# A change to a kernel

A Trainium2 kernel in raw Bass. Each change is traced through the code before it is run; then its result is given, and at the end why.

## The inputs

From the reference program:

~~~python
D_MODEL = 1024
BATCH = 1
SEQ = 512
DEPTH = 1
GRID_W = 64
CTX_LEN = 256
N_HEADS = 8
QK_NOPE_DIM = 64
QK_ROPE_DIM = 32
V_HEAD_DIM = 64
Q_LORA_RANK = 384
KV_LORA_RANK = 256
ROPE_THETA = 10000.0
CONV_DIM = 512
CONV_WIDTH = 3
D_FF = 2816
Q_BLOCK = 128
EPS = 1e-6
ATTN_DIM = N_HEADS * V_HEAD_DIM
KV_END = KV_LORA_RANK
KR_END = KV_END + QK_ROPE_DIM
Q_END = KR_END + Q_LORA_RANK
CX_END = Q_END + CONV_DIM
CB_END = CX_END + CONV_DIM
CC_END = CB_END + CONV_DIM
GA_END = CC_END + D_MODEL
GC_END = GA_END + D_MODEL
IN_COLS = GC_END
kernel_name = 'hybrid_mla_shortconv_convffn_dit_block'
_drawn_inputs = setup_inputs
def setup_inputs(seed: int = 0) -> dict:
    key = jax.random.key(seed)
    ks = jax.random.split(key, 24)
    L, D = DEPTH, D_MODEL
    def nrm(k, shape, fan_in, gain=1.0):
        return jax.random.normal(k, shape, jnp.float32) * (gain * fan_in ** -0.5)
    def norm_gain(k, shape):
        return 1.0 + 0.05 * jax.random.normal(k, shape, jnp.float32)
    def bias(k, shape):
        return 0.02 * jax.random.normal(k, shape, jnp.float32)
    return {
        'x': jax.random.normal(ks[0], (BATCH, SEQ, D), jnp.float32),
        'c': jax.random.normal(ks[1], (BATCH, D), jnp.float32),
        'ctx': jax.random.normal(ks[2], (BATCH, CTX_LEN, D), jnp.float32),
        'c_ctx': jax.random.normal(ks[3], (D,), jnp.float32),
        'w_ada': nrm(ks[4], (L, D, 6 * D), D, 0.5),
        'b_ada': bias(ks[5], (L, 6 * D)),
        'norm1_g': norm_gain(ks[6], (L, D)),
        'w_in': nrm(ks[7], (L, D, IN_COLS), D),
        'q_norm_g': norm_gain(ks[8], (L, Q_LORA_RANK)),
        'kv_norm_g': norm_gain(ks[9], (L, KV_LORA_RANK)),
        'w_uq': nrm(ks[10], (L, Q_LORA_RANK, N_HEADS * (QK_NOPE_DIM + QK_ROPE_DIM)), Q_LORA_RANK),
        'w_ukv': nrm(ks[11], (L, KV_LORA_RANK, N_HEADS * (QK_NOPE_DIM + V_HEAD_DIM)), KV_LORA_RANK),
        'conv_w': nrm(ks[12], (L, CONV_WIDTH, CONV_DIM), CONV_WIDTH),
        'conv_b': bias(ks[13], (L, CONV_DIM)),
        'w_attn_out': nrm(ks[14], (L, ATTN_DIM, D), ATTN_DIM),
        'w_conv_out': nrm(ks[15], (L, CONV_DIM, D), CONV_DIM),
        'w_o': nrm(ks[16], (L, D, D), D),
        'norm2_g': norm_gain(ks[17], (L, D)),
        'w_up': nrm(ks[18], (L, D, 2 * D_FF), D),
        'ffn_conv_w': nrm(ks[19], (L, CONV_WIDTH, 2 * D_FF), CONV_WIDTH),
        'ffn_conv_b': bias(ks[20], (L, 2 * D_FF)),
        'w_down': nrm(ks[21], (L, D_FF, D), D_FF),
        'final_g': norm_gain(ks[22], (D,)),
    }
def setup_inputs(seed=0):
    import zlib
    import numpy as np
    out = dict(_drawn_inputs(seed))
    spreads = {}
    factors = {'ctx': 8.0,
     'c_ctx': 4.159,
     'norm1_g': 3.045,
     'q_norm_g': 8.0,
     'kv_norm_g': 8.0,
     'w_uq': 4.16,
     'conv_b': 26.147,
     'norm2_g': 3.579,
     'ffn_conv_b': 8.0}
    for name, (base, spread) in spreads.items():
        noise = np.random.default_rng([zlib.crc32(name.encode()), seed]).standard_normal(out[name].shape)
        drawn = base * np.exp(spread * noise) if base else spread * noise
        out[name] = __import__('jax').numpy.asarray(drawn.astype(out[name].dtype))
    for name, factor in factors.items():
        out[name] = (out[name] * factor).astype(out[name].dtype)
    return out
~~~

## The kernel

This version passes the check below. Parts that the changes do not touch are left out, as marked.

~~~python
from contextlib import ExitStack
import numpy as np
import concourse.bass as bass
from concourse import mybir
F32 = mybir.dt.float32
F32R = mybir.dt.float32r
ACT = mybir.ActivationFunctionType
ALU = mybir.AluOpType
AX = mybir.AxisListType
P = 128
D = 1024
T = 512
C = 256
K = T + C
GRID_W = 64
HEADS = 8
NOPE, ROPE, VDIM = 64, 32, 64
QK = NOPE + ROPE
QR, KVR = 384, 256
CONV = 512
FF = 2816
# ... lines 22 to 30 left out
DT = D // P
QT, KVT, CT, FT = QR // P, KVR // P, CONV // P, FF // P
TT, CTT, KT = T // P, C // P, K // P
SCALE = float(QK) ** -0.5
SLOTS = 4
UNIT = 1024
BANK = 512
R_C, R_CC, R_BADA, R_N1, R_N2, R_FG = 0, 8, 16, 64, 72, 80
R_QG = 88
R_KVG = R_QG + QT
R_CB = R_KVG + KVT
R_CW = R_CB + CT
R_END0 = R_CW + 3 * CT
R_FW = P
R_FB = R_FW + 6 * FT
R_END = R_FB + 2 * FT
U_ADA = 0
U_Q = U_ADA + 2 * DT
U_KV = U_Q + QT
U_KR = U_KV + KVT
U_UQ = U_KR + 1
U_V = U_UQ + HEADS // 2
U_N = U_V + 1
U_CONV = U_N + 1
# ... lines 55 to 60 left out
def build(nc, x, c, ctx, c_ctx, w_ada, b_ada, norm1_g, w_in, q_norm_g, kv_norm_g, w_uq, w_ukv, conv_w,
# ... lines 62 to 64 left out
    with stack:
        def sem(name):
            return stack.enter_context(nc.semaphore(name))
        def sb(name, shape, dt=F32, scope=stack):
            return scope.enter_context(nc.sbuf_tensor(name, shape, dt))
# ... lines 70 to 74 left out
        work = sb("work", [P, 6, T])
        tab = sb("tab", [P, T])
        ident = sb("ident", [P, P])
        ones = sb("ones", [P, P])
        eps = sb("eps", [P, 1])
        prm = sb("prm", [P, R_END])
# ... lines 81 to 83 left out
        cvec = sb("cvec", [P, DT, 2])
        small = sb("small", [P, 32])
        early = ExitStack()
        xt = sb("xt", [P, KT, D], scope=early)
# ... lines 88 to 90 left out
        chi = sb("chi", [P, DT, C], F32R, scope=early)
        clo = sb("clo", [P, DT, C], F32R, scope=early)
        xnT = sb("xnT", [P, DT, K], scope=early)
        ht = sb("ht", [P, 2, K], scope=early)
        early.close()
        att = ExitStack()
        qhi = sb("qhi", [P, HEADS, T], F32R, scope=att)
        qlo = sb("qlo", [P, HEADS, T], F32R, scope=att)
# ... lines 99 to 105 stand in the diff
        ptlo = sb("ptlo", [P, KT, T], F32R, scope=att)
        ckhi = sb("ckhi", [P, KVT, K], F32R, scope=att)
        cklo = sb("cklo", [P, KVT, K], F32R, scope=att)
        khi = sb("khi", [P, 2, K], F32R, scope=att)
        klo = sb("klo", [P, 2, K], F32R, scope=att)
        vs = sb("vs", [P, KT, HEADS, 2 * VDIM], F32R, scope=att)
        pr = ExitStack()
        ckraw = sb("ckraw", [P, KVT, K], scope=pr)
# ... lines 114 to 142 left out
        ps = stack.enter_context(nc.psum_tensor("ps", [P, 8, BANK], F32))
        def wide(bank):
            return ps[:, bank:bank + 2, :].rearrange("p b n -> p (b n)")[:, 0:K]
        raw_loaded = [sem(f"raw_loaded{s}") for s in range(SLOTS)]
        w_hi, w_lo, w_used = sem("w_hi"), sem("w_lo"), sem("w_used")
        S = {}
        def s(name):
            if name not in S:
                S[name] = sem(name)
            return S[name]
        def wait(e, semaphore, value):
            if not (isinstance(value, int) and value <= 0):
                e.wait_ge(semaphore, value)
# ... lines 156 to 170 left out
        def column_tile(slot, w, c0, kt=DT):
# ... lines 172 to 183 left out
        def plain(t, slot, n=UNIT):
# ... lines 185 to 199 left out
        def split_hi(act, u, slot):
            arrived(act, u, slot)
            wait(act, w_used, u - SLOTS + 1)
            rv, hv, _ = views(u, slot)
            for n, (r, h) in enumerate(zip(rv, hv)):
                ins = nc.scalar.activation(h, r, ACT.Copy)
            ins.then_inc(w_hi, 1)
        def split_lo(e, u, slot, engine=None):
            e.wait_ge(w_hi, u + 1)
            rv, hv, lv = views(u, slot)
            for r, h, l in zip(rv, hv, lv):
                ins = (engine or nc.gpsimd).tensor_tensor(out=l, in0=r, in1=h.bitcast(F32), op=ALU.subtract)
            ins.then_inc(w_lo, 1)
# ... lines 213 to 219 left out
        def keys_ready(e, pair, part):
            if (pair, part) == (HEADS // 2 - 1, 1):
                used(e, U_N)
            else:
                e.wait_ge(s("k_ps"), 2 * pair + part + 1)
        flat = work[:].rearrange("p a n -> p (a n)")
        sqk = [flat[:, m * K:(m + 1) * K] for m in range(2)]
        def qval(h):
            return (work[:, 3, :], qtmp[:])[h % 2]
        def probs(g):
            if g % 3 < 2:
                return prob[:, g % 3, :]
            return flat[:, 2 * T:2 * T + K]
        kraw = flat[:, 2 * T + K:2 * T + 2 * K]
        def neg_max(g):
            return small[:, 14 + g % 4:15 + g % 4]
# ... lines 236 to 243 stand in the diff
            pe.matmul(o, l[0], r[0], start=start, stop=False)
            pe.matmul(o, l[0], r[1], start=False, stop=False)
            return pe.matmul(o, l[1], r[0], start=False, stop=stop)
        def project(pe, o, slot, hi, lo, kt=DT, k0=0, start=True, stop=True):
            for k in range(kt):
                last = mm3(pe, o, (tile_of(whi, slot, k0 + k), tile_of(wlo, slot, k0 + k)),
                           (hi[:, k, :], lo[:, k, :]), start and k == 0, stop and k == kt - 1)
            return last
        def x3_add(dve, d):
            dve.wait_ge(s("x3_sq"), d + 1)
            if d == 0:
                nc.vector.tensor_copy(work[:, 2, :], work[:, 0, :]).then_inc(s("x3_ssq"), 1)
            else:
                dve.wait_ge(s("x3_ssq"), d)
                nc.vector.tensor_tensor(out=work[:, 2, :], in0=work[:, 2, :], in1=work[:, d % 2, :], op=ALU.add).then_inc(s("x3_ssq"), 1)
# ... lines 259 to 268 stand in the diff
            for m in range(KVT):
                u = U_KV + m
                load(sp, u, u % SLOTS, column_tile(u % SLOTS, w_in, m * P))
            kr = raw[:, U_KR % SLOTS, 0:DT * QK].rearrange("p (k n) -> p k n", n=QK)
            load(sp, U_KR, U_KR % SLOTS, [(kr[:, k:k + 4, :], rows_of(w_in, k, k + 4, KR_END - QK, QK)) for k in (0, 4)])
            for m in range(4):
                slot = (U_UQ + m) % SLOTS
                view = raw[:, slot, 0:2 * QT * QK].rearrange("p (k h n) -> p k h n", k=QT, n=QK)
                load(sp, U_UQ + m, slot, [(view[:, :, h, :], rows_of(w_uq, 0, QT, (2 * m + h) * QK, QK)) for h in (0, 1)])
# ... lines 278 to 284 left out
            def load_ada2(n, k, g):
# ... lines 286 to 288 left out
                rows = w_ada[k * P:(k + 1) * P, :] if isinstance(k, int) else w_ada[bass.ds(k * P, P), :]
# ... lines 290 to 327 left out
            for n in range(2):
                sp.wait_ge(s("y_act"), TT * (n + 1))
                sp.wait_ge(s("y_dve"), 3 * (n + 1))
                sp.dma_start(out_v[:, :, n * 512:(n + 1) * 512], yo[:, :, n * 512:(n + 1) * 512]).then_inc(s("stored"), 16)
            sp.wait_ge(s("stored"), 32)
        @block.gpsimd
        def _(pool):
            nc.gpsimd.memset(ident[:], 0.0).then_inc(s("consts"), 1)
            nc.gpsimd.memset(ones[:], 1.0).then_inc(s("consts"), 1)
            nc.gpsimd.memset(eps[:], EPS).then_inc(s("consts"), 1)
            pool.wait_ge(s("consts"), 3)
# ... lines 339 to 356 stand in the diff
                src = kraw[h % 2 * NOPE:(h % 2 + 1) * NOPE, :]
                nc.gpsimd.tensor_scalar(khi[0:NOPE, h % 2, :], src, 1.0, None, ALU.mult).then_inc(s("k_hi"), 1)
                if h % 2 == 0:
                    pool.wait_ge(s("k_hi"), h + 1)
                    nc.gpsimd.tensor_tensor(out=klo[0:NOPE, 0, :], in0=src, in1=khi[0:NOPE, 0, :].bitcast(F32),
                                            op=ALU.subtract).then_inc(s("k_lo_even"), 1)
            def diagonals(h):
                pool.wait_ge(s("rsum"), h + 1)
                wait(pool, s("r_ps"), h)
                nc.gpsimd.tensor_tensor(out=diag.rearrange("p (t n) -> p t n", n=P), in0=ident[:].unsqueeze(1).to_broadcast([P, TT, P]),
                                        in1=inv_sum.unsqueeze(2).to_broadcast([P, TT, P]), op=ALU.mult).then_inc(s("diag"), 1)
# ... lines 368 to 392 left out
            pool.wait_ge(s("o_lo"), HEADS)
            for u in range(U_CONV + 4, U_MERGE):
                split_lo(pool, u, u % SLOTS)
            with pool.Fori(0, (U_DOWN - U_MERGE) // 4) as i:
                for n in range(4):
                    split_lo(pool, U_MERGE + 4 * i + n, n)
            with pool.Fori(0, FT // 4) as i:
                for n in range(4):
                    split_lo(pool, U_DOWN + 4 * i + n, n)
            for k in range(FT // 4 * 4, FT):
# ... lines 403 to 436 stand in the diff
                                     .rearrange("p (k n) -> p k n", n=P), ACT.Copy).then_inc(s("xT_act"), 1)
            for u in range(U_ADA, U_Q):
                split_hi(act, u, u % SLOTS)
                if u % 2 == 1 and u // 2 < KT:
                    t = u // 2
                    act.wait_ge(s(f"x_loaded{t}"), 16)
                    wait(act, s("x_ssq"), t)
                    nc.scalar.activation(ht[:].rearrange("p a n -> p (a n)")[:, 0:D], xt[:, t, :], ACT.Square,
                                         accum_out=small[:, t:t + 1]).then_inc(s("x_ssq"), 1)
                    act.wait_ge(s("x_ssq"), t + 1)
                    nc.scalar.activation(small[:, 8 + t:9 + t], small[:, t:t + 1], ACT.Sqrt, bias=eps[:, 0:1],
                                         scale=1.0 / D).then_inc(s("x_rms"), 1)
# ... lines 449 to 451 left out
            split_hi(act, U_Q + 1, (U_Q + 1) % SLOTS)
            used(act, U_Q - 1)
            nc.scalar.activation(rows1[:, 0:D], ps[0:4, 0:2, :].rearrange("p b n -> p (b n)"), ACT.Copy).then_inc(s("rows1_act"), 1)
            split_hi(act, U_Q + 2, (U_Q + 2) % SLOTS)
            act.wait_ge(s("mods1"), 8)
            for n in range(2 * DT):
                k, (lo, hi, to, g, m) = n % DT, ((0, T, hhi, 0, mod), (T, K, chi, 1, modc))[n // DT]
                nc.scalar.activation(to[:, k, :], xnT[:, k, lo:hi], ACT.Identity, bias=m[:, k:k + 1],
# ... lines 460 to 497 stand in the diff
                else:
# ... lines 499 to 516 stand in the diff
                act.wait_ge(s("pv_ps"), 2 * h + 2)
                wait(act, s("o_sum"), h)
                nc.scalar.activation(work[r, 0, :], ps[VDIM:P, 7, :], ACT.Copy).then_inc(s("o_part"), 1)
            def output_hi(h):
                r = slice((h % 2) * VDIM, (h % 2 + 1) * VDIM)
                act.wait_ge(s("o_val"), h + 1)
                nc.scalar.activation(qhi[r, h // 2 * 2, :], work[r, 1, :], ACT.Copy).then_inc(s("o_hi"), 1)
# ... lines 524 to 547 left out
            for j in range(CT):
# ... lines 549 to 556 left out
                nc.scalar.activation(y, work[:, 3 * (j % 2) + 1, :], ACT.Identity, bias=prm[:, R_CB + j:R_CB + j + 1],
                                     scale=prm[:, R_CW + CT + j:R_CW + CT + j + 1]).then_inc(s("c_mid"), 1)
# ... lines 559 to 596 left out
            for k in range(DT):
                act.wait_ge(s("h2_t"), k + 1)
                nc.scalar.activation(hhi[:, k, :], work[:, k % 2, :], ACT.Identity,
                                     bias=mod[:, 3 * DT + k:3 * DT + k + 1]).then_inc(s("h2_hi"), 1)
            def up(i, first):
                for jj in range(2):
                    j = 2 * i + jj
                    for n in range(2):
# ... lines 605 to 609 left out
                        nc.scalar.activation(work[:, 3 * jj + n, :], ps[:, 2 * jj + n, :], ACT.Identity,
                                             bias=col(prm, R_FB + n * FT + j),
                                             scale=col(prm, R_FW + 2 * FT + n * FT + j)).then_inc(s("up_mid"), 1)
# ... lines 613 to 626 left out
            for d in range(DT):
                act.wait_ge(s("x3_sum"), d + 1)
                wait(act, s("x3_ssq"), d - 1)
                nc.scalar.activation(work[:, d % 2, :], x2T[:, d, :], ACT.Square).then_inc(s("x3_sq"), 1)
                nc.scalar.activation(yT[:, d, :], x2T[:, d, :], ACT.Copy, scale=prm[:, R_FG + d:R_FG + d + 1]).then_inc(s("y_t"), 1)
            act.wait_ge(s("x3stat_ps"), 1)
            nc.scalar.activation(small[:, 0:TT], ps[:, 7, 0:TT], ACT.Sqrt, bias=eps[:, 0:1], scale=1.0 / D).then_inc(s("x3_rms"), 1)
            for d in (3, 7):
                act.wait_ge(s("x3_rinv"), 1)
                act.wait_ge(s("y_ps"), d + 1)
                for t in range(TT):
                    nc.scalar.activation(yo[:, t, d * P:(d + 1) * P], ps[:, d, t * P:(t + 1) * P], ACT.Copy,
# ... lines 639 to 646 stand in the diff
                dve.wait_ge(s("xT_ps"), t + 1)
                nc.vector.tensor_copy(xnT[:, 0:4, t * P:(t + 1) * P], ps[:, 4 + 2 * (t % 2), :]
                                      .rearrange("p (k n) -> p k n", n=P)).then_inc(s("xT_dve"), 1)
            for u in range(U_ADA, U_Q):
                split_lo(dve, u, u % SLOTS, nc.vector)
                if u % 2 == 1 and u // 2 < KT:
                    t = u // 2
                    dve.wait_ge(s("x_rms"), t + 1)
                    nc.vector.reciprocal(small[:, 24 + t:25 + t], small[:, 8 + t:9 + t]).then_inc(s("x_rinv"), 1)
                    dve.wait_ge(s("x_rinv"), t + 1)
# ... lines 657 to 665 stand in the diff
            dve.wait_ge(s("mods1"), 2)
            for n, m in enumerate((mod[:, 0:2 * DT], modc[:])):
                nc.vector.tensor_tensor(out=m, in0=cols[:, 2 + n, :], in1=m, op=ALU.add).then_inc(s("mods1"), 1)
            dve.wait_ge(s("mods1"), 4)
            for g, m in ((0, mod), (1, modc)):
                nc.vector.scalar_tensor_tensor(out=gain[:, g, :], in0=m[:, DT:2 * DT], scalar=1.0, in1=prm[:, R_N1:R_N1 + DT],
                                               op0=ALU.add, op1=ALU.mult).then_inc(s("mods1"), 2)
            for n in range(2 * DT):
                k, (lo, hi, dst, src) = n % DT, ((0, T, hlo, hhi), (T, K, clo, chi))[n // DT]
                dve.wait_ge(s("h_t"), n + 1)
                dve.wait_ge(s("h_hi"), n + 1)
                nc.vector.tensor_tensor(out=dst[:, k, :], in0=ht[:, n % 2, lo:hi], in1=src[:, k, :].bitcast(F32),
# ... lines 678 to 751 stand in the diff
                nc.vector.reciprocal(inv_sum, exp_sum(TT * h, TT)).then_inc(s("rsum"), 1)
            def output_value(h):
                r = slice((h % 2) * VDIM, (h % 2 + 1) * VDIM)
                dve.wait_ge(s("o_part"), h + 1)
                wait(dve, s("o_lo"), h)
                nc.vector.tensor_tensor(out=work[r, 1, :], in0=ps[0:VDIM, 7, :], in1=work[r, 0, :], op=ALU.add).then_inc(s("o_sum"), 1)
# ... lines 758 to 769 stand in the diff
                if g + 2 < HEADS * TT:
                    maxima(g + 2)
                if t == 2:
                    inverse(h)
                dve.wait_ge(s("pt_hi"), 2 * g + 1)
                nc.vector.tensor_tensor(out=ptlo[:, 0:4, t * P:(t + 1) * P], in0=ps[:, 4, :].rearrange("p (k n) -> p k n", n=P),
                                        in1=pthi[:, 0:4, t * P:(t + 1) * P].bitcast(F32), op=ALU.subtract).then_inc(s("pt_lo0"), 1)
# ... lines 777 to 905 left out
            nc.vector.reciprocal(small[:, 4:4 + TT], small[:, 0:TT]).then_inc(s("x3_rinv"), 1)
            dve.wait_ge(s("x3_rinv"), 1)
            inv = small[:, 4:4 + TT].unsqueeze(2).to_broadcast([P, TT, P])
            for d in (0, 1, 2, 4, 5, 6):
                dve.wait_ge(s("y_ps"), d + 1)
                nc.vector.tensor_tensor(out=yo[:, :, d * P:(d + 1) * P], in0=ps[:, d, :].rearrange("p (t n) -> p t n", n=P),
                                        in1=inv, op=ALU.mult).then_inc(s("y_dve"), 1)
# ... lines 913 to 920 stand in the diff
            for u in range(U_ADA, U_Q):
                k, half = (u - U_ADA) // 2, (u - U_ADA) % 2
                unit(u)
                for b in range(2):
                    for w in (whi, wlo):
                        last = pe.matmul(ps[:, 2 * half + b, :], chl[:, k, :], tile_of(w, u % SLOTS, b, 512),
                                         start=k == 0 and w is whi, stop=k == DT - 1 and w is wlo)
                last.then_inc(w_used, 1)
                t = u // 2
                if u % 2 == 1 and t < KT:
                    pe.wait_ge(s("x_norm"), t + 1)
                    wait(pe, s("xT_dve"), t - 1)
                    wait(pe, s("xT_act"), t - 1)
                    for m in range(DT):
# ... lines 935 to 961 stand in the diff
                if n == 0:
                    pe.wait_ge(s("h_lo"), 2 * DT)
# ... lines 964 to 980 stand in the diff
                wait(pe, s("q_nope"), h - 3)
                slot = (U_UQ + h // 2) % SLOTS
                for k in range(QT):
                    w = tuple(t[:, slot, (2 * k + h % 2) * P:(2 * k + h % 2 + 1) * P] for t in (whi, wlo))
                    last = mm3(pe, ps[:, 4 + h % 4, :], w, (cqhi[:, k, :], cqlo[:, k, :]), k == 0, k == QT - 1)
                last.then_inc(s("q_ps") if h % 2 == 0 else w_used, 1)
            def keys(pair, part):
                lo, hi = ((0, T), (T, K))[part]
                slot = U_N % SLOTS
                wait(pe, s("k_raw"), 2 * pair + part)
                wait(pe, s("o_val"), 2 * pair - 2)
                for k in range(KVT):
# ... lines 993 to 1019 stand in the diff
                    last = mm3(pe, ps[:, 2 * (g % 2) + bank, 0:hi - lo], q,
                               (khi[0:QK, h % 2, lo:hi], klo[0:QK, h % 2, lo:hi]), True, True)
                last.then_inc(s("s_ps"), 1)
            def transposes(g):
                pe.wait_ge(s("p_exp"), g + 1)
                for half, lo, hi in ((0, 0, 4), (1, 4, KT)):
                    wait(pe, s("pt_lo" if half else "pt_lo0"), g)
                    for kt in range(lo, hi):
                        last = pe.transpose(ps[:, 4 + half, (kt - lo) * P:(kt - lo + 1) * P], probs(g)[:, kt * P:(kt + 1) * P], ident[:])
                    last.then_inc(s("t_ps" if half else "t_ps0"), 1)
            def output(h, half):
# ... lines 1031 to 1033 left out
                for kt in range(KT):
                    for n, p_ in enumerate((pthi, ptlo)):
                        last = pe.matmul(ps[:, 7, q], vs[:, kt, h, :], p_[:, kt, q], start=kt == 0 and n == 0,
# ... lines 1037 to 1184 left out
    table = np.zeros((2, 2, 2, axis // 2, T), np.float32)
    for a, at in enumerate((t // GRID_W, t % GRID_W)):
        ang = (inv[:, None] * at[None, :].astype(np.float32)).astype(np.float32)
        table[0, a] = np.cos(ang)
        table[1, a, 0] = -np.sin(ang)
        table[1, a, 1] = np.sin(ang)
# ... lines 1191 to 1208 left out
~~~

## The check

Each version is built for the chip and then run in the instruction-level simulator with its race detector on. The run must end, and the outputs must be finite and agree with the reference within bounds. A version can fail by a data race, a semaphore race, a deadlock, NaN or inf, wrong values, a read of memory that it has not written, or a refusal by the build. The simulator fills memory that was never written with NaN and refuses most reads of bytes that still belong to an earlier tile. The race detector takes semaphore waits and drains, with what follows from them, as order. Queue order serves between TensorE's matmuls and transposes, except in the row-tile case below; on another engine it does not order a compute instruction's write after an earlier compute instruction's read, whatever the distance. It also counts as data races, when nothing orders them, two engines on one PSUM bank and 32-partition quadrant, reads included; two matmuls from different row tiles of one tiling mode into one bank and quadrant; and two Pool instructions in which different Q7 cores both read or both write the same 16 partitions, the cores being counted from each operand's start partition. A wait on an engine's compute instruction covers its earlier compute instructions. Most reads of SBUF or PSUM bytes last written under another tensor's name are refused, padding included.

## Change 1, to the kernel above

~~~diff
--- before.py
+++ after.py
@@ -99,7 +99,8 @@
         cq = ExitStack()
         cqhi = sb("cqhi", [P, QT, T], F32R, scope=cq)
         cqlo = sb("cqlo", [P, QT, T], F32R, scope=cq)
-        cqraw = sb("cqraw", [P, QT, T], scope=cq)
+        krot = sb("krot", [P, K], scope=cq)
+        krot2 = sb("krot2", [P, T], scope=cq)
         qtmp = sb("qtmp", [P, T], scope=cq)
         cq.close()
         pthi = sb("pthi", [P, KT, T], F32R, scope=att)
@@ -236,8 +237,12 @@
         def exp_sum(g, n=1):
             return small[:, 18 + g % 8:18 + g % 8 + n]
         inv_sum = small[:, 8:8 + TT]
+        q_rms = small[:, 4:4 + TT]
+        q_scale = small[:, 26:26 + TT]
+        def neg_bias(g):
+            return small[:, g % 4:g % 4 + 1]
         diag = work[:, 5, :]
-        G = flat[:, 0:3 * P].rearrange("p (g n) -> p g n", n=P)
+        G = flat[:, 0:4 * P].rearrange("p (g n) -> p g n", n=P)
         def tile_of(t, slot, k, n=P):
             return t[:, slot, k * n:(k + 1) * n]
         def mm3(pe, o, l, r, start, stop):
@@ -259,10 +264,32 @@
         block = stack.enter_context(nc.Block())
         @block.sync
         def _(sp):
+            def rows_to(g, r0, a, n):
+                sp.dma_start(G[r0:r0 + n, g, :], a).then_inc(s("prm_loaded" if g == 0 else "prm_ffn_loaded"), 16)
+            fw = ffn_conv_w.rearrange("k (r n) -> (k r) n", n=P)
+            small_loads = [
+                (0, R_BADA - 16, b_ada.rearrange("(r n) -> r n", n=P), 48),
+                (0, R_N1 - 16, norm1_g.rearrange("(r n) -> r n", n=P), DT),
+                (0, R_N2 - 16, norm2_g.rearrange("(r n) -> r n", n=P), DT),
+                (0, R_FG - 16, final_g.rearrange("(r n) -> r n", n=P), DT),
+                (0, R_QG - 16, q_norm_g.rearrange("(r n) -> r n", n=P), QT),
+                (0, R_KVG - 16, kv_norm_g.rearrange("(r n) -> r n", n=P), KVT),
+                (0, R_CB - 16, conv_b.rearrange("(r n) -> r n", n=P), CT),
+                (0, R_CW - 16, conv_w.rearrange("k (r n) -> (k r) n", n=P), 3 * CT),
+                (1, 0, fw[0:P, :], P),
+                (2, 0, fw[P:6 * FT, :], 6 * FT - P),
+                (2, 6 * FT - P, ffn_conv_b.rearrange("(r n) -> r n", n=P), 2 * FT)]
             for u in range(U_ADA, U_Q):
                 k, at = (u - U_ADA) // 2, (u - U_ADA) % 2 * D
                 load(sp, u, u % SLOTS, [(raw[:, u % SLOTS, n:n + 512], w_ada[k * P:(k + 1) * P, at + n:at + n + 512])
                                         for n in (0, 512)])
+                if u % 2 == 1 and u // 2 < KT:
+                    t = u // 2
+                    rows = x[t * P:(t + 1) * P, :] if t < TT else ctx[(t - TT) * P:(t - TT + 1) * P, :]
+                    sp.dma_start(xt[:, t, :], rows).then_inc(s(f"x_loaded{t}"), 16)
+                if u >= 5:
+                    rows_to(*small_loads[u - 5])
+            sp.dma_start(tab[64:P, :], rope_tab).then_inc(s("tab_loaded"), 16)
             for m in range(QT):
                 u = U_Q + m
                 load(sp, u, u % SLOTS, column_tile(u % SLOTS, w_in, KR_END + m * P))
@@ -339,18 +366,25 @@
             nc.gpsimd.affine_select(out=ident[:], in_=ident[:], compare_op=ALU.not_equal, fill=1.0, base=0,
                                     pattern=[[-1, P]], channel_multiplier=1).then_inc(s("consts"), 1)
             nc.gpsimd.memset(chl[:].bitcast(F32), 0.0).then_inc(s("chl_zero"), 1)
+            pool.wait_ge(w_lo, U_Q + 1)
+            split_lo(pool, U_Q + 1, (U_Q + 1) % SLOTS)
             pool.wait_ge(s("mods1"), 8)
             for n in range(2 * DT):
                 k, (lo, hi, g, m) = n % DT, ((0, T, 0, mod), (T, K, 1, modc))[n // DT]
                 wait(pool, s("h_lo"), n - 1)
                 nc.gpsimd.tensor_scalar(ht[:, n % 2, lo:hi], xnT[:, k, lo:hi], gain[:, g, k:k + 1],
                                         m[:, k:k + 1], ALU.mult, ALU.add).then_inc(s("h_t"), 1)
-                if n == 4:
-                    pool.wait_ge(w_lo, U_Q)
-                if n in (4, 8, 11, 14):
-                    split_lo(pool, U_Q + (4, 8, 11, 14).index(n), (U_Q + (4, 8, 11, 14).index(n)) % SLOTS)
-            for u in range(U_Q + 4, U_CONV):
+                if n in (7, 11):
+                    split_lo(pool, U_Q + 2 + (7, 11).index(n), (U_Q + 2 + (7, 11).index(n)) % SLOTS)
+            for u in range(U_Q + 4, U_V):
                 split_lo(pool, u, u % SLOTS)
+            for h in range(HEADS):
+                pool.wait_ge(s("q_hi"), h + 1)
+                nc.gpsimd.tensor_tensor(out=qlo[0:QK, h, :], in0=qval(h)[0:QK, :], in1=qhi[0:QK, h, :].bitcast(F32),
+                                        op=ALU.subtract).then_inc(s("q_lo"), 1)
+                if h in (1, 3):
+                    split_lo(pool, U_V + h // 2, (U_V + h // 2) % SLOTS)
+            pool.wait_ge(s("q_lo"), HEADS)
             def keys_split(h):
                 pool.wait_ge(s("k_raw"), h // 2 * 2 + 2)
                 wait(pool, s("s_ps"), TT * (h - 1))
@@ -403,34 +437,16 @@
                 split_lo(pool, U_DOWN + k, k % 4)
         @block.scalar
         def _(act):
-            def rows_to(g, r0, a, n):
-                act.dma_start(G[r0:r0 + n, g, :], a).then_inc(s("prm_loaded" if g == 0 else "prm_ffn_loaded"), 16)
-            rows_to(0, R_C, c.rearrange("a (r n) -> (a r) n", n=P), 8)
-            rows_to(0, R_CC, c_ctx.rearrange("(r n) -> r n", n=P), 8)
-            rows_to(0, R_BADA, b_ada.rearrange("(r n) -> r n", n=P), 48)
-            rows_to(0, R_N1, norm1_g.rearrange("(r n) -> r n", n=P), DT)
-            rows_to(0, R_N2, norm2_g.rearrange("(r n) -> r n", n=P), DT)
-            rows_to(0, R_FG, final_g.rearrange("(r n) -> r n", n=P), DT)
-            rows_to(0, R_QG, q_norm_g.rearrange("(r n) -> r n", n=P), QT)
-            rows_to(0, R_KVG, kv_norm_g.rearrange("(r n) -> r n", n=P), KVT)
-            rows_to(0, R_CB, conv_b.rearrange("(r n) -> r n", n=P), CT)
-            rows_to(0, R_CW, conv_w.rearrange("k (r n) -> (k r) n", n=P), 3 * CT)
-            for t in range(TT):
-                act.dma_start(xt[:, t, :], x[t * P:(t + 1) * P, :]).then_inc(s(f"x_loaded{t}"), 16)
-            for t in range(CTT):
-                act.dma_start(xt[:, TT + t, :], ctx[t * P:(t + 1) * P, :]).then_inc(s(f"x_loaded{TT + t}"), 16)
-            fw = ffn_conv_w.rearrange("k (r n) -> (k r) n", n=P)
-            rows_to(1, 0, fw[0:P, :], P)
-            rows_to(2, 0, fw[P:6 * FT, :], 6 * FT - P)
-            rows_to(2, 6 * FT - P, ffn_conv_b.rearrange("(r n) -> r n", n=P), 2 * FT)
-            act.dma_start(tab[64:P, :], rope_tab).then_inc(s("tab_loaded"), 16)
-            act.wait_ge(s("prm"), 1)
-            nc.scalar.activation(cvec[:].rearrange("p k s -> p s k"), prm[:, 0:2 * DT].rearrange("p (s k) -> p s k", k=DT),
+            for n, v in enumerate((c.rearrange("a (r n) -> (a r) n", n=P), c_ctx.rearrange("(r n) -> r n", n=P))):
+                act.dma_start(G[n * DT:(n + 1) * DT, 3, :], v).then_inc(s("c_loaded"), 16)
+            act.wait_ge(s("consts"), 4)
+            nc.scalar.activation(small[:, 30:31], eps[:, 0:1], ACT.Silu).then_inc(s("table"), 1)
+            act.wait_ge(s("c_ps"), 1)
+            nc.scalar.activation(cvec[:].rearrange("p k s -> p s k"), ps[:, 7, 0:2 * DT].rearrange("p (s k) -> p s k", k=DT),
                                  ACT.Silu).then_inc(s("cvec"), 1)
             act.wait_ge(s("cvec"), 1)
             act.wait_ge(s("chl_zero"), 1)
             nc.scalar.activation(chl[:, :, 0:2], cvec[:], ACT.Copy).then_inc(s("chl_hi"), 1)
-            act.wait_ge(s("consts"), 4)
             def xT_copy(t):
                 act.wait_ge(s("xT_ps"), t + 1)
                 nc.scalar.activation(xnT[:, 4:8, t * P:(t + 1) * P], ps[:, 5 + 2 * (t % 2), :]
@@ -460,38 +476,43 @@
                                      scale=gain[:, g, k:k + 1]).then_inc(s("h_hi"), 1)
                 if n == DT - 1:
                     split_hi(act, U_KV, U_KV % SLOTS)
+            def keys_raw(pair, part):
+                lo, hi = ((0, T), (T, K))[part]
+                keys_ready(act, pair, part)
+                wait(act, s("k_lo_even"), pair)
+                wait(act, s("k_lo_odd"), pair)
+                nc.scalar.activation(kraw[:, lo:hi], ps[:, 6, 0:hi - lo], ACT.Copy).then_inc(s("k_raw"), 1)
             for m in range(QT):
                 used(act, U_Q + m)
                 nc.scalar.activation(work[:, 3 + m, :], ps[:, m, :], ACT.Square).then_inc(s("p_sq"), 1)
-                nc.scalar.activation(cqraw[:, m, :], ps[:, m, :], ACT.Copy).then_inc(s("p_raw"), 1)
+                nc.scalar.activation(cqhi[:, m, :], ps[:, m, :], ACT.Copy, scale=prm[:, R_QG + m:R_QG + m + 1]).then_inc(s("cq_hi"), 1)
                 split_hi(act, U_KV + 1 + m, (U_KV + 1 + m) % SLOTS)
             act.wait_ge(s("qstat_ps"), 1)
-            nc.scalar.activation(work[:, 4, :], ps[:, 3, :], ACT.Sqrt, bias=eps[:, 0:1], scale=1.0 / QR).then_inc(s("q_rms"), 1)
+            nc.scalar.activation(q_rms, ps[:, 3, 0:TT], ACT.Sqrt, bias=eps[:, 0:1], scale=1.0 / QR).then_inc(s("q_rms"), 1)
             for m in range(KVT):
                 used(act, U_KV + m)
                 nc.scalar.activation(sqk[m], wide(4 + 2 * m), ACT.Square).then_inc(s("p_sq"), 1)
                 nc.scalar.activation(ckraw[:, m, :], wide(4 + 2 * m), ACT.Copy).then_inc(s("p_raw"), 1)
                 split_hi(act, U_UQ + 1 + m, (U_UQ + 1 + m) % SLOTS)
-                if m == 0:
-                    for mm in range(QT):
-                        act.wait_ge(s("cq_t"), mm + 1)
-                        nc.scalar.activation(cqhi[:, mm, :], cqraw[:, mm, :], ACT.Copy).then_inc(s("cq_hi"), 1)
-            split_hi(act, U_UQ + 3, (U_UQ + 3) % SLOTS)
             act.wait_ge(s("kstat_ps"), 1)
             nc.scalar.activation(sqk[1], wide(2), ACT.Sqrt, bias=eps[:, 0:1], scale=1.0 / KVR).then_inc(s("k_rms"), 1)
+            nc.scalar.activation(small[:, 31:32], eps[:, 0:1], ACT.Exp).then_inc(s("table"), 1)
+            split_hi(act, U_UQ + 3, (U_UQ + 3) % SLOTS)
             for h in range(HEADS):
                 query_ready(act, h)
                 wait(act, s("q_lo"), h - 1)
-                nc.scalar.activation(qval(h)[0:NOPE, :], ps[0:NOPE, 4 + h % 4, :], ACT.Copy, scale=SCALE).then_inc(s("q_nope"), 1)
+                nc.scalar.activation(qval(h)[0:NOPE, :], ps[0:NOPE, 4 + h % 4, :], ACT.Copy).then_inc(s("q_nope"), 1)
                 act.wait_ge(s("q_rope"), 3 * h + 3)
                 act.wait_ge(s("q_nope"), h + 1)
                 nc.scalar.activation(qhi[0:QK, h, :], qval(h)[0:QK, :], ACT.Copy).then_inc(s("q_hi"), 1)
                 if h in (1, 3):
                     split_hi(act, U_V + h // 2, (U_V + h // 2) % SLOTS)
-                if h == 3:
+                if h == 2:
                     for m in range(KVT):
                         act.wait_ge(s("ck_t"), m + 1)
                         nc.scalar.activation(ckhi[:, m, :], ckraw[:, m, :], ACT.Copy).then_inc(s("ck_hi"), 1)
+            keys_raw(0, 0)
+            keys_raw(0, 1)
             for kt in range(KT):
                 if kt < KT - 1:
                     act.wait_ge(s("v_ps"), kt + 1)
@@ -499,18 +520,10 @@
                     used(act, U_V)
                 nc.scalar.activation(vs[:, kt, :, 0:VDIM], ps[:, kt % 4, :].rearrange("p (h n) -> p h n", n=VDIM),
                                      ACT.Copy).then_inc(s("v_hi"), 1)
-            def keys_raw(pair, part):
-                lo, hi = ((0, T), (T, K))[part]
-                keys_ready(act, pair, part)
-                wait(act, s("k_lo_even"), pair)
-                wait(act, s("k_lo_odd"), pair)
-                nc.scalar.activation(kraw[:, lo:hi], ps[:, 6, 0:hi - lo], ACT.Copy).then_inc(s("k_raw"), 1)
-            keys_raw(0, 0)
-            keys_raw(0, 1)
             def exps(g):
-                act.wait_ge(s("nmax"), g + 1)
+                act.wait_ge(s("nbias"), g + 1)
                 wait(act, s("t_ps"), g - 2)
-                nc.scalar.activation(probs(g), wide(2 * (g % 2)), ACT.Exp, bias=neg_max(g), scale=1.0,
+                nc.scalar.activation(probs(g), wide(2 * (g % 2)), ACT.Exp, bias=neg_bias(g), scale=q_scale[:, g % TT:g % TT + 1],
                                      accum_out=exp_sum(g)).then_inc(s("p_exp"), 1)
             def output_part(h):
                 r = slice((h % 2) * VDIM, (h % 2 + 1) * VDIM)
@@ -639,8 +652,6 @@
                                          scale=small[:, 4 + t:5 + t]).then_inc(s("y_act"), 1)
         @block.vector
         def _(dve):
-            dve.wait_ge(s("prm_ps"), 1)
-            nc.vector.tensor_copy(prm[:, 0:R_END0], ps[:, 7, 0:R_END0]).then_inc(s("prm"), 1)
             dve.wait_ge(s("chl_hi"), 1)
             nc.vector.tensor_tensor(out=chl[:, :, 2:4], in0=cvec[:], in1=chl[:, :, 0:2].bitcast(F32), op=ALU.subtract).then_inc(s("chl_lo"), 1)
             def xT_copy(t):
@@ -657,9 +668,13 @@
                     nc.vector.tensor_scalar(xt[:, t, :], xt[:, t, :], small[:, 24 + t:25 + t], None, ALU.mult).then_inc(s("x_norm"), 1)
                 if u % 2 == 1 and 1 <= u // 2 <= KT:
                     xT_copy(u // 2 - 1)
+            split_lo(dve, U_Q, U_Q % SLOTS, nc.vector)
+            dve.wait_ge(s("prm_ps"), 1)
+            nc.vector.tensor_copy(prm[:, 2 * DT:R_END0], ps[:, 7, 0:R_END0 - 2 * DT]).then_inc(s("prm"), 1)
             used(dve, U_Q - 1)
             nc.vector.tensor_copy(rows1[:, D:2 * D], ps[0:4, 2:4, :].rearrange("p b n -> p (b n)")).then_inc(s("rows1_dve"), 1)
             dve.wait_ge(s("cols1_ps"), 1)
+            dve.wait_ge(s("prm"), 1)
             cols = ps[:, 4, 0:8 * DT].rearrange("p (m s) -> p s m", s=4)
             for n, m in enumerate((mod[:, 0:2 * DT], modc[:])):
                 nc.vector.tensor_tensor(out=m, in0=cols[:, n, :], in1=prm[:, R_BADA:R_BADA + 2 * DT], op=ALU.add).then_inc(s("mods1"), 1)
@@ -678,74 +693,74 @@
                                         op=ALU.subtract).then_inc(s("h_lo"), 1)
             dve.wait_ge(s("prm_ffn_ps"), 1)
             nc.vector.tensor_copy(prm[:, R_FW:R_END], ps[:, 7, R_FW:R_END]).then_inc(s("prm_ffn"), 1)
-            for m in range(1, QT):
-                dve.wait_ge(s("p_sq"), m + 1)
-                wait(dve, s("q_sum"), m - 1)
-                nc.vector.tensor_tensor(out=work[:, 3, :], in0=work[:, 3, :], in1=work[:, 3 + m, :], op=ALU.add).then_inc(s("q_sum"), 1)
-            dve.wait_ge(s("q_rms"), 1)
-            nc.vector.reciprocal(work[:, 5, :], work[:, 4, :]).then_inc(s("q_rinv"), 1)
-            dve.wait_ge(s("q_rinv"), 1)
-            for m in range(QT):
-                nc.vector.scalar_tensor_tensor(out=cqraw[:, m, :], in0=cqraw[:, m, :], scalar=prm[:, R_QG + m:R_QG + m + 1],
-                                               in1=work[:, 5, :], op0=ALU.mult, op1=ALU.mult).then_inc(s("cq_t"), 1)
             for m in range(QT):
                 dve.wait_ge(s("cq_hi"), m + 1)
-                nc.vector.tensor_tensor(out=cqlo[:, m, :], in0=cqraw[:, m, :], in1=cqhi[:, m, :].bitcast(F32),
-                                        op=ALU.subtract).then_inc(s("cq_lo"), 1)
+                nc.vector.scalar_tensor_tensor(out=cqlo[:, m, :], in0=ps[:, m, :], scalar=prm[:, R_QG + m:R_QG + m + 1],
+                                               in1=cqhi[:, m, :].bitcast(F32), op0=ALU.mult, op1=ALU.subtract).then_inc(s("cq_lo"), 1)
+                if m >= 1:
+                    dve.wait_ge(s("p_sq"), m + 1)
+                    wait(dve, s("q_sum"), m - 1)
+                    nc.vector.tensor_tensor(out=work[:, 3, :], in0=work[:, 3, :], in1=work[:, 3 + m, :], op=ALU.add).then_inc(s("q_sum"), 1)
+            dve.wait_ge(s("q_rms"), 1)
+            nc.vector.reciprocal(q_scale, q_rms).then_inc(s("q_rinv"), 1)
+            dve.wait_ge(s("q_rinv"), 1)
+            nc.vector.tensor_scalar(q_scale, q_scale, SCALE, None, ALU.mult).then_inc(s("q_rinv"), 1)
             dve.wait_ge(s("p_sq"), QT + 2)
             nc.vector.tensor_tensor(out=sqk[0], in0=sqk[0], in1=sqk[1], op=ALU.add).then_inc(s("k_ssq"), 1)
+            dve.wait_ge(s("k_rms"), 1)
+            nc.vector.reciprocal(sqk[0], sqk[1]).then_inc(s("k_rinv"), 1)
             used(dve, U_KR)
             dve.wait_ge(s("tab_loaded"), 16)
-            kr = work[NOPE:QK, 3:5, :].rearrange("p a n -> p (a n)")
-            tmp = work[NOPE:QK, 5, :]
+            kr, tmp = krot[NOPE:QK, :], krot2[NOPE:QK, :]
             nc.vector.tensor_tensor(out=kr[:, 0:T], in0=ps[NOPE:QK, 0, :], in1=tab[NOPE:QK, :], op=ALU.mult).then_inc(s("kr"), 1)
             nc.vector.tensor_tensor(out=tmp, in0=ps[QK:P, 0, :], in1=tab[QK:P, :], op=ALU.mult).then_inc(s("kr"), 1)
             nc.vector.tensor_copy(kr[:, T:K], ps[NOPE:QK, 1, 0:C]).then_inc(s("kr"), 1)
             dve.wait_ge(s("kr"), 3)
             nc.vector.tensor_tensor(out=kr[:, 0:T], in0=kr[:, 0:T], in1=tmp, op=ALU.add).then_inc(s("kr"), 1)
-            dve.wait_ge(s("kr"), 4)
-            for b in range(2):
-                nc.vector.tensor_copy(khi[NOPE:QK, b, :], kr[:, 0:K]).then_inc(s("kr"), 1)
-            dve.wait_ge(s("kr"), 6)
-            for b in range(2):
-                nc.vector.tensor_tensor(out=klo[NOPE:QK, b, :], in0=kr[:, 0:K], in1=khi[NOPE:QK, b, :].bitcast(F32),
+            def rotary_key_split(b):
+                dve.wait_ge(s("kr"), 4)
+                nc.vector.tensor_copy(khi[NOPE:QK, b, :], kr).then_inc(s("kr"), 1)
+                dve.wait_ge(s("kr"), 5 + 2 * b)
+                nc.vector.tensor_tensor(out=klo[NOPE:QK, b, :], in0=kr, in1=khi[NOPE:QK, b, :].bitcast(F32),
                                         op=ALU.subtract).then_inc(s("kr"), 1)
-            dve.wait_ge(s("kr"), 8)
             def value_lo(kt):
                 dve.wait_ge(s("v_hi"), kt + 1)
                 nc.vector.tensor_tensor(out=vs[:, kt, :, VDIM:], in0=ps[:, kt % 4, :].rearrange("p (h n) -> p h n", n=VDIM),
                                         in1=vs[:, kt, :, 0:VDIM].bitcast(F32), op=ALU.subtract).then_inc(s("v_lo"), 1)
+            def keys_lo(h):
+                dve.wait_ge(s("k_hi"), h + 1)
+                nc.vector.tensor_tensor(out=klo[0:NOPE, 1, :], in0=kraw[NOPE:P, :], in1=khi[0:NOPE, 1, :].bitcast(F32),
+                                        op=ALU.subtract).then_inc(s("k_lo_odd"), 1)
             for h in range(HEADS):
                 r1, r2 = work[NOPE:QK, 4, :], work[NOPE:QK, 5, :]
                 query_ready(dve, h)
                 wait(dve, s("q_rope"), 3 * h)
                 for n, (r, at) in enumerate(((r1, NOPE), (r2, QK))):
-                    nc.vector.scalar_tensor_tensor(out=r, in0=ps[at:at + ROPE, 4 + h % 4, :], scalar=SCALE, in1=tab[at:at + ROPE, :],
-                                                   op0=ALU.mult, op1=ALU.mult).then_inc(s("q_rope"), 1)
+                    nc.vector.tensor_tensor(out=r, in0=ps[at:at + ROPE, 4 + h % 4, :], in1=tab[at:at + ROPE, :],
+                                            op=ALU.mult).then_inc(s("q_rope"), 1)
                 dve.wait_ge(s("q_rope"), 3 * h + 2)
                 wait(dve, s("q_lo"), h - 1)
                 nc.vector.tensor_tensor(out=qval(h)[NOPE:QK, :], in0=r1, in1=r2, op=ALU.add).then_inc(s("q_rope"), 1)
-                dve.wait_ge(s("q_hi"), h + 1)
-                nc.vector.tensor_tensor(out=qlo[0:QK, h, :], in0=qval(h)[0:QK, :], in1=qhi[0:QK, h, :].bitcast(F32),
-                                        op=ALU.subtract).then_inc(s("q_lo"), 1)
-                if h == 1:
-                    dve.wait_ge(s("k_rms"), 1)
-                    nc.vector.reciprocal(sqk[0], sqk[1]).then_inc(s("k_rinv"), 1)
+                if h < KVT:
                     dve.wait_ge(s("k_rinv"), 1)
-                    for m in range(KVT):
-                        nc.vector.scalar_tensor_tensor(out=ckraw[:, m, :], in0=ckraw[:, m, :], scalar=prm[:, R_KVG + m:R_KVG + m + 1],
-                                                       in1=sqk[0], op0=ALU.mult, op1=ALU.mult).then_inc(s("ck_t"), 1)
-                if h == 4:
-                    for m in range(KVT):
-                        dve.wait_ge(s("ck_hi"), m + 1)
-                        nc.vector.tensor_tensor(out=cklo[:, m, :], in0=ckraw[:, m, :], in1=ckhi[:, m, :].bitcast(F32),
-                                                op=ALU.subtract).then_inc(s("ck_lo"), 1)
+                    nc.vector.scalar_tensor_tensor(out=ckraw[:, h, :], in0=ckraw[:, h, :], scalar=prm[:, R_KVG + h:R_KVG + h + 1],
+                                                   in1=sqk[0], op0=ALU.mult, op1=ALU.mult).then_inc(s("ck_t"), 1)
+                if h in (3, 4):
+                    m = h - 3
+                    dve.wait_ge(s("ck_hi"), m + 1)
+                    nc.vector.tensor_tensor(out=cklo[:, m, :], in0=ckraw[:, m, :], in1=ckhi[:, m, :].bitcast(F32),
+                                            op=ALU.subtract).then_inc(s("ck_lo"), 1)
+            for b in range(2):
+                rotary_key_split(b)
+            keys_lo(1)
             for kt in range(KT):
                 value_lo(kt)
             def maxima(g):
                 dve.wait_ge(s("s_ps"), g + 1)
                 wait(dve, s("p_exp"), g - 3)
                 nc.vector.reduce_max(neg_max(g), wide(2 * (g % 2)), AX.X, negate=True).then_inc(s("nmax"), 1)
+                dve.wait_ge(s("nmax"), g + 1)
+                nc.vector.tensor_tensor(out=neg_bias(g), in0=neg_max(g), in1=q_scale[:, g % TT:g % TT + 1], op=ALU.mult).then_inc(s("nbias"), 1)
             def inverse(h):
                 dve.wait_ge(s("p_exp"), TT * (h + 1))
                 wait(dve, s("diag"), h)
@@ -758,12 +773,7 @@
                 dve.wait_ge(s("o_sum"), h + 1)
                 dve.wait_ge(s("r_ps"), h + 1)
                 nc.vector.tensor_tensor(out=work[r, 1, :], in0=ps[r, 6, :], in1=work[r, 1, :], op=ALU.mult).then_inc(s("o_val"), 1)
-            def keys_lo(h):
-                dve.wait_ge(s("k_hi"), h + 1)
-                nc.vector.tensor_tensor(out=klo[0:NOPE, 1, :], in0=kraw[NOPE:P, :], in1=khi[0:NOPE, 1, :].bitcast(F32),
-                                        op=ALU.subtract).then_inc(s("k_lo_odd"), 1)
             maxima(0)
-            keys_lo(1)
             maxima(1)
             for g in range(HEADS * TT):
                 h, t = g // TT, g % TT
@@ -913,8 +923,8 @@
         @block.tensor
         def _(pe):
             pe.wait_ge(s("consts"), 4)
-            pe.wait_ge(s("prm_loaded"), 16 * 10)
-            pe.transpose(ps[:, 7, 0:R_END0], G[0:R_END0, 0, :], ident[0:R_END0, 0:R_END0]).then_inc(s("prm_ps"), 1)
+            pe.wait_ge(s("c_loaded"), 32)
+            pe.transpose(ps[:, 7, 0:2 * DT], G[0:2 * DT, 3, :], ident[0:2 * DT, 0:2 * DT]).then_inc(s("c_ps"), 1)
             pe.wait_ge(s("chl_lo"), 1)
             def unit(u):
                 pe.wait_ge(w_lo, u + 1)
@@ -935,27 +945,31 @@
                         last = pe.transpose(ps[:, 4 + 2 * (t % 2) + m // 4, (m % 4) * P:(m % 4 + 1) * P],
                                             xt[:, t, m * P:(m + 1) * P], ident[:])
                     last.then_inc(s("xT_ps"), 1)
+                if u == U_Q - 2:
+                    pe.wait_ge(s("prm_loaded"), 16 * 8)
+                    pe.wait_ge(s("xT_act"), KT)
+                    n = R_END0 - 2 * DT
+                    pe.transpose(ps[:, 7, 0:n], G[0:n, 0, :], ident[0:n, 0:n]).then_inc(s("prm_ps"), 1)
             pe.wait_ge(s("rows1_act"), 1)
             pe.wait_ge(s("rows1_dve"), 1)
             pe.wait_ge(s("xT_dve"), KT)
             for m in range(2 * DT):
                 last = pe.transpose(ps[:, 4, 4 * m:4 * m + 4], rows1[:, m * P:(m + 1) * P], ident[0:4, 0:4])
             last.then_inc(s("cols1_ps"), 1)
-            pe.wait_ge(s("xT_act"), KT)
+            pe.wait_ge(s("prm"), 1)
             pe.wait_ge(s("prm_ffn_loaded"), 16 * 3)
             pe.transpose(ps[:, 7, P:2 * P], G[:, 1, :], ident[:])
             n = R_END - 2 * P
             pe.transpose(ps[:, 7, 2 * P:R_END], G[0:n, 2, :], ident[0:n, 0:n]).then_inc(s("prm_ffn_ps"), 1)
-            for k in range(DT):
-                pe.wait_ge(s("h_lo"), k + 1)
-                for m in range(QT):
-                    u = U_Q + m
-                    if k == 0:
-                        unit(u)
+            for m in range(QT):
+                u = U_Q + m
+                unit(u)
+                for k in range(DT):
+                    if m == 0:
+                        pe.wait_ge(s("h_lo"), k + 1)
                     last = mm3(pe, ps[:, m, :], (tile_of(whi, u % SLOTS, k), tile_of(wlo, u % SLOTS, k)),
                                (hhi[:, k, :], hlo[:, k, :]), k == 0, k == DT - 1)
-                    if k == DT - 1:
-                        last.then_inc(w_used, 1)
+                last.then_inc(w_used, 1)
             for n, u in enumerate((U_KV, U_KV + 1, U_KR)):
                 bank = (4, 6, 0)[n]
                 unit(u)
@@ -964,17 +978,19 @@
                 if n == 1:
                     pe.wait_ge(s("prm_ffn"), 1)
                     pe.wait_ge(s("q_sum"), QT - 1)
-                    pe.matmul(ps[:, 3, :], ones[:], work[:, 3, :], start=True, stop=True).then_inc(s("qstat_ps"), 1)
+                    for t in range(TT):
+                        last = pe.matmul(ps[:, 3, t:t + 1], work[:, 3, t * P:(t + 1) * P], ones[:, 0:1], start=True, stop=True)
+                    last.then_inc(s("qstat_ps"), 1)
                 if n == 2:
-                    pe.wait_ge(s("p_raw"), QT)
+                    pe.wait_ge(s("cq_lo"), QT)
                 project(pe, ps[:, bank + 1, 0:C], u % SLOTS, chi, clo)
+                if n == 2:
+                    pe.wait_ge(s("k_ssq"), 1)
+                    pe.wait_ge(s("q_rms"), 1)
+                    pe.matmul(ps[:, 3, 0:C], ones[:], sqk[0][:, T:K], start=True, stop=True)
+                    pe.matmul(ps[:, 2, :], ones[:], sqk[0][:, 0:T], start=True, stop=True).then_inc(s("kstat_ps"), 1)
                 project(pe, ps[:, bank, :], u % SLOTS, hhi, hlo).then_inc(w_used, 1)
-            pe.wait_ge(s("k_ssq"), 1)
-            pe.wait_ge(s("q_rms"), 1)
-            pe.matmul(ps[:, 3, 0:C], ones[:], sqk[0][:, T:K], start=True, stop=True)
-            pe.matmul(ps[:, 2, :], ones[:], sqk[0][:, 0:T], start=True, stop=True).then_inc(s("kstat_ps"), 1)
-            pe.wait_ge(s("cq_lo"), QT)
-            pe.wait_ge(s("p_raw"), QT + KVT)
+            pe.wait_ge(s("p_raw"), KVT)
             for h in range(HEADS):
                 unit(U_UQ + h // 2)
                 wait(pe, s("q_rope"), 3 * (h - 3))
@@ -993,27 +1009,31 @@
                     w = tuple(t[:, slot, k * 512 + pair * P:k * 512 + (pair + 1) * P] for t in (whi, wlo))
                     last = mm3(pe, ps[:, 6, 0:hi - lo], w, (ckhi[:, k, lo:hi], cklo[:, k, lo:hi]), k == 0, k == KVT - 1)
                 last.then_inc(w_used if (pair, part) == (HEADS // 2 - 1, 1) else s("k_ps"), 1)
-            unit(U_V)
             pe.wait_ge(s("ck_lo"), KVT)
             pe.wait_ge(s("k_rms"), 1)
-            pe.wait_ge(s("kr"), 8)
-            slot = U_V % SLOTS
-            for kt in range(KT):
+            pe.wait_ge(s("kr"), 4)
+            pe.wait_ge(s("q_rope"), 3 * (HEADS - 1))
+            pe.wait_ge(s("q_nope"), HEADS - 1)
+            unit(U_N)
+            def values(kt):
+                slot = U_V % SLOTS
                 wait(pe, s("v_lo"), kt - 3)
                 for k in range(KVT):
                     last = mm3(pe, ps[:, kt % 4, :], (ckhi[:, k, kt * P:(kt + 1) * P], cklo[:, k, kt * P:(kt + 1) * P]),
                                (tile_of(whi, slot, k, 512), tile_of(wlo, slot, k, 512)), k == 0, k == KVT - 1)
                 last.then_inc(s("v_ps") if kt < KT - 1 else w_used, 1)
-            unit(U_N)
-            pe.wait_ge(s("q_lo"), HEADS - 1)
             keys(0, 0)
+            values(0)
             keys(0, 1)
+            for kt in range(1, KT):
+                values(kt)
             def scores(g):
                 h, t = g // TT, g % TT
                 wait(pe, s("p_exp"), g - 1)
                 if g == 0:
                     pe.wait_ge(s("q_lo"), HEADS)
                     pe.wait_ge(s("v_lo"), KT)
+                    pe.wait_ge(s("kr"), 8)
                 pe.wait_ge(s(("k_lo_even", "k_lo_odd")[h % 2]), h // 2 + 1)
                 q = tuple(x_[0:QK, h, t * P:(t + 1) * P] for x_ in (qhi, qlo))
                 for bank, lo, hi in ((1, T, K), (0, 0, T)):
~~~

### Trace

1. The hunks in order.
- Allocation: `cqraw` (6144 B per partition) goes; `krot` (3072) and `krot2` (2048) come, and `qtmp` moves down 1024 B.
- Names: `q_rms` is small 4:8, `q_scale` 26:30 and `neg_bias` 0:4. `G` gets a fourth group, flat 384:512.
- sync: parameter rows, `x`/`ctx` and `tab` are loaded between the w_ada units.
- gpsimd: takes split U_Q+1, then splits at n=7 and 11, then the `qlo` loop with splits U_V and U_N.
- scalar: `c` loads into G group 3, a Silu and an Exp warm-up, `cqhi` straight from PSUM, `keys_raw(0, *)` before the value copies, and exps with scale and bias.
- vector: `prm` copied later, `cqlo` from PSUM, a [P,4] q statistic, `krot`, the rotary split after the queries, and `nbias`.
- tensor: `c_ps`, `prm_ps` at u=14, U_Q unit by unit, small stat matmuls, kstat inside U_KR, and keys(0,0) before the values. The wait on q_lo 7 ahead of the keys is gone.

2. Constants: U_Q=16, U_KV=19, U_KR=21, U_UQ=22, U_V=26, U_N=27, U_CONV=28. R_QG=88, R_KVG=91, R_CB=93, R_CW=97, R_END0=109. SBUF shrinks by 1024 B in that scope.

3. Do the DMA counts meet their waits? `small_loads` has 11 entries, and u=5..15 issues indices 0..10. Eight go to group 0, and `16 * 8` is waited at u=14. Three go to groups 1 and 2, for `16 * 3`. `c_loaded` gets 2×16=32. The Trainium skill's DMA page says partial sums on a shared semaphore mean little. Each wait here is for the full total, so all rows have landed.

4. Bank 7. `c_ps` writes columns 0:16 and `cvec` reads them. PE then waits for `chl_lo`, which follows `chl_hi` and `cvec`, before transposes for t=1 reach bank 7. At u=14 `pe.wait_ge(s("xT_act"), KT)` asks for the sixth copy. Its PE input was issued at u=11; the act call site lies in left-out lines 449-451. The `prm` copy takes ps 0:93 into prm 16:109, so R_BADA=16 maps to row 0. The ffn transposes wait for `prm`, which closes the reuse.

5. Who makes each `w_lo` value? DVE makes 1..17 (units 0..16). Pool waits for 17, then makes 18. At n=7 and 11 it makes 19 and 20, units 20..25 give 26, and h=1 and h=3 give 27 and 28. The increments are ordered and no number is doubled. For h=1, pool needs w_hi 27, which act makes after q_hi(1) with w_used 23 (unit 22). No cycle appears.

6. cq path. Act squares bank m, then writes `cqhi`; DVE reads bank m after `cq_hi` m+1. For U_KR PE rewrites banks 0 and 1 after `pe.wait_ge(s("cq_lo"), QT)`, and that wait also covers act's earlier reads. In the passing version `cqraw` and `cqhi` were already written before the U_KV or U_KR projections had ended, so those bytes lie clear of `chi` and `clo`. `krot` is written only after `used(dve, U_KR)`.

7. Statistic. The four N=1 matmuls put token t*128+p at column t of bank 3. Each has start=True. The Trainium skill's PSUM page states that this clears bits and not data, so all four columns survive. `q_scale` is SCALE/rms. With q left unnormalised, exp(q_scale·s − q_scale·max) gives the same softmax.

8. `small`. neg_bias(g) replaces what exps(g-4) read, and `wait(dve, s("p_exp"), g - 3)` covers that read. The second `q_scale` write gets no wait of its own, but `dve.wait_ge(s("nmax"), g + 1)` covers earlier DVE work. Act waits for `nbias`. Columns 30 and 31 fit in 32.

9. kstat in U_KR: k_ssq needs p_sq 5, hence w_used for unit 20, which was given before n=2. Banks 2 and 3 are free after `cq_lo` 3 and `q_rms`. `p_raw` is now 2, and the queries wait for `KVT`=2.

10. Query loop. The qval slots alternate between work[:,3,:] and `qtmp`.
- h=0: act writes work 3 with no q_lo wait.
- h=2: act waits for q_lo 1, so qlo(0) has been read.
- h=7: act waits for q_lo 6, meaning qlo(0..5) are done. It also waits for q_rope 24.
- DVE at h=7 likewise waits for q_lo 6 only.
- Pool's qlo(6) is the seventh increment, and it reads `qval(6)[0:QK, :]` = work[0:96,3,:] = flat 1536:2048.
For two iterations of this loop the slots are protected.

11. What is written next over work 3? `kraw = flat[:, 2 * T + K:2 * T + 2 * K]` is flat 1792:2560. keys_raw(0,0) writes `kraw[:, 0:512]` = flat 1792:2304 on all 128 partitions. It shares flat 1792:2048 on partitions 0..95 with pool's qlo(6) read. Does anything order that read first?

12. The waits before that write:
- Act's own stream gives q_lo 6 and q_rope 24. `wait(act, s("k_lo_even"), 0)` and its odd twin are skipped as nonpositive.
- `keys_ready` waits for k_ps 1, from PE's keys(0,0).
- PE before it waits for ck_lo 2, k_rms, kr 4, q_rope 21 and q_nope 7, then `unit(U_N)` = w_lo 28. In `keys` the k_raw and o_val waits are nonpositive.
- ck_lo 2 comes from DVE at h=4. q_rope 21 comes from DVE at h=6, which waited for q_lo 5. q_nope 7 is the act write that qlo(6) consumes.
- w_lo 28 comes from pool at h=3, three iterations before qlo(6).
None reaches q_lo 7. The old line `pe.wait_ge(s("q_lo"), HEADS - 1)` supplied exactly that, and it is removed. `pe.wait_ge(s("q_lo"), HEADS)` now stands only in scores(0), after keys_raw(0,0).

13. Could the left-out `query_ready` body carry it? At h=7 it concerns the PE query result, and PE's printed query loop waits on q_rope and q_nope only. A q_lo wait there is not evident. DVE also called it before its own q_lo increment in the old version.

14. Remaining places. Pool's `pool.wait_ge(s("q_lo"), HEADS)` orders `keys_split` after the q reads across Q7 cores, but it does not bind act's write. DVE's r1 reads in work 4 are ordered by q_rope 24. Rotary counts run 5,6,7,8, and scores(0) waits for kr 8. The value banks 0..3 are guarded by kr 4 and k_rms.

15. Weighing. Numbers, counts and space hold. The fault is a write after read between pool's qlo(6) and act's keys_raw(0,0), over work[0:96,3,256:512]. It stands on every schedule as a missing order, even where the timing would be benign. The forecast is that the race detector reports it, with no earlier deadlock or uninitialised read found.

Verdict before the run: it fails with a data race (chance of passing: 6 in 100).

### Result

The version failed with a data race.

~~~text
RaceCondition: Single-core race (core 0)
WRITE(work) without proper synchronization with prior op READ(work) which is Pool instruction #54, but this WRITE is only synchronized with Pool instructions through #53.
Prior Instruction I-775 :  PL TensorTensor wait:S[q_hi]>=7 out=[dt.float32r@qlo_set+3072:[[4096, 96], [1, 512]]] in=[dt.float32@work_set+1536:[[3072, 96], [1, 512]], dt.float32@qhi_set+3072:[[4096, 96], [1, 512]]] op=AluOpType.subtract  update:S[q_lo]++1
Current Instruction I-1186 : ACT Activation wait:S[k_ps]>=1 out=[dt.float32@work_set+1792:[[3072, 128], [1, 512]]] in=[dt.float32@ps_set+3072:[[4096, 128], [1, 512]], 0, 1, 0] func=ActivationFunctionType.Copy  update:S[k_raw]++1
~~~

## Trying a fix

Steps 11 and 12 already found this. Prior I-775 is Pool's `qlo(6)` reading work +1536; current I-1186 is `keys_raw(0, 0)` writing work +1792, covered only through Pool #53. Act must wait for q_lo 7 right there, leaving PE's earlier start of the keys intact.

~~~diff
--- before.py
+++ after.py
@@ -512,4 +512,5 @@
                         act.wait_ge(s("ck_t"), m + 1)
                         nc.scalar.activation(ckhi[:, m, :], ckraw[:, m, :], ACT.Copy).then_inc(s("ck_hi"), 1)
+            act.wait_ge(s("q_lo"), HEADS - 1)
             keys_raw(0, 0)
             keys_raw(0, 1)
~~~

The seventh q_lo increment is `qlo(6)` itself, so the copy into `kraw` now follows that read. `qlo(7)` reads `qtmp`, outside `kraw`, and `work[:, 4, :]` is covered by act's wait for q_rope 24. No cycle appears: Pool needs only q_hi 7 and the w_hi increments for U_V and U_N, all issued earlier by act. No allocation or count changes. The remaining risk is a later fault in left-out lines that the first message hid. Chance of passing: 87 in 100.

The patched version passed the check.

The pass confirms that `act.wait_ge(s("q_lo"), HEADS - 1)` cures the fault; the patched version was not run on a chip. It gives up overlap between Pool's head-6 subtraction and the first key copy. "Act must wait" is too strong: PE's dropped line before `keys(0, 0)` would also order that copy, but would take PE's earlier start of the keys back. "Pool needs only q_hi 7" and w_hi is false: `pool.wait_ge(s("mods1"), 8)`, for one, needs DVE too.

## Why change 1 failed

The rule is the check's: semaphore waits or drains, with what follows from them, must order a write after an earlier read of the same bytes by another engine. The Trainium skill's architecture overview calls unsynced concurrent access to the same memory a real hazard. Before the change, DVE did the subtraction, and PE's `pe.wait_ge(s("q_lo"), HEADS - 1)` before the keys protected its input. A chip could compute a wrong `qlo` for head 6 if Pool lags.

The trace in hindsight. The forecast of a data race was right. Steps 10 to 12 decided it, and they hold. Step 1 is false for `tab`: its load stands after the loop over the w_ada units, not between them. Step 8 is loosely worded in "The second `q_scale` write gets no wait of its own": `dve.wait_ge(s("q_rinv"), 1)` stands directly before it; what is missing is a wait for q_rinv 2, and the nmax wait covers that. Step 13 rested on the left-out `query_ready`; its argument from the old DVE order excludes q_lo 8 at h=7, not q_lo 7. Its "only" is false: `unit(U_UQ + h // 2)` in that loop also waits for w_lo, up to 26, which Pool makes before its `qlo` loop, so it does not reach q_lo 7 either. The message settles the doubt about `query_ready`. Step 4 leaned on a left-out ACT call site, and the patched version's pass shows no fault there.

To carry over. When a read moves to another engine or a semaphore wait is dropped, recount, for each later write that aliases the bytes read (here `kraw` over `work[:, 3, :]`), which instruction of the reading engine the remaining waits and drains reach, directly or through other engines.
